# A change to a kernel

A Trainium2 kernel in raw Bass. Each change is traced through the code before it is run; then its result is given, and at the end why.

## The inputs

From the reference program:

~~~python
D_MODEL = 2048
BATCH = 1
SEQ = 512
DEPTH = 1
CHUNK = 64
WINDOW = 128
WINDOW_CHUNKS = WINDOW // CHUNK
ROPE_THETA = 10000.0
EPS = 1e-6
Q_BLOCK = 128
MASK_VALUE = -1e30
A_HEADS = 16
A_KV_HEADS = 2
A_HEAD_DIM = 64
A_WIDTH = A_HEADS * A_HEAD_DIM
B_HEADS = 8
B_Q_LORA = 512
B_KV_LORA = 256
B_NOPE = 128
B_ROPE = 64
B_V = 128
B_WIDTH = B_HEADS * B_V
MIX_WIDTH = A_WIDTH + B_WIDTH
A_Q_COLS = A_WIDTH
A_K_COLS = A_KV_HEADS * A_HEAD_DIM
A_V_COLS = A_KV_HEADS * A_HEAD_DIM
A_G_COLS = A_WIDTH
B_CQ_COLS = B_Q_LORA
B_CKV_COLS = B_KV_LORA
B_KR_COLS = B_ROPE
B_G_COLS = B_WIDTH
IN_COLS = A_Q_COLS + A_K_COLS + A_V_COLS + A_G_COLS + B_CQ_COLS + B_CKV_COLS + B_KR_COLS + B_G_COLS
kernel_name = "hybrid_swa_sink_mla_gated_block"
_drawn_inputs = setup_inputs
def setup_inputs(seed: int = 0) -> dict:
    key = jax.random.key(seed)
    ks = jax.random.split(key, 10)
    f32 = jnp.float32
    x = jax.random.normal(ks[0], (BATCH, SEQ, D_MODEL), f32)
    norm_in_w = 1.0 + 0.02 * jax.random.normal(ks[1], (D_MODEL,), f32)
    w_in = jax.random.normal(ks[2], (D_MODEL, IN_COLS), f32) * D_MODEL ** -0.5
    sinks_a = jax.random.normal(ks[3], (A_HEADS,), f32)
    q_a_norm_w = 1.0 + 0.02 * jax.random.normal(ks[4], (B_Q_LORA,), f32)
    w_q_b = jax.random.normal(ks[5], (B_Q_LORA, B_HEADS * (B_NOPE + B_ROPE)), f32) * B_Q_LORA ** -0.5
    kv_a_norm_w = 1.0 + 0.02 * jax.random.normal(ks[6], (B_KV_LORA,), f32)
    w_kv_b = jax.random.normal(ks[7], (B_KV_LORA, B_HEADS * (B_NOPE + B_V)), f32) * B_KV_LORA ** -0.5
    w_out = jax.random.normal(ks[8], (MIX_WIDTH, D_MODEL), f32) * MIX_WIDTH ** -0.5
    final_norm_w = 1.0 + 0.02 * jax.random.normal(ks[9], (D_MODEL,), f32)
    return {"x": x, "norm_in_w": norm_in_w, "w_in": w_in, "sinks_a": sinks_a,
            "q_a_norm_w": q_a_norm_w, "w_q_b": w_q_b, "kv_a_norm_w": kv_a_norm_w,
            "w_kv_b": w_kv_b, "w_out": w_out, "final_norm_w": final_norm_w}
def setup_inputs(seed=0):
    import zlib
    import numpy as np
    out = dict(_drawn_inputs(seed))
    spreads = {}
    factors = {'norm_in_w': 8.0,
     'sinks_a': 8.0,
     'q_a_norm_w': 8.0,
     'kv_a_norm_w': 8.0,
     'final_norm_w': 2.786}
    for name, (base, spread) in spreads.items():
        noise = np.random.default_rng([zlib.crc32(name.encode()), seed]).standard_normal(out[name].shape)
        drawn = base * np.exp(spread * noise) if base else spread * noise
        out[name] = __import__('jax').numpy.asarray(drawn.astype(out[name].dtype))
    for name, factor in factors.items():
        out[name] = (out[name] * factor).astype(out[name].dtype)
    return out
~~~

## The kernel

This version passes the check below. Parts that the changes do not touch are left out, as marked.

~~~python
from contextlib import ExitStack
import concourse.bass as bass
import numpy as np
from concourse import mybir
ALU = mybir.AluOpType
ACT = mybir.ActivationFunctionType
AX = mybir.AxisListType
F32 = mybir.dt.float32
F32R = mybir.dt.float32r
BF16 = mybir.dt.bfloat16
P = 128
D_MODEL, SEQ = 2048, 512
CHUNK = 64
EPS = 1e-6
MASK_VALUE = -1e30
A_HEADS, A_KV_HEADS, A_DIM = 16, 2, 64
B_HEADS, B_NOPE, B_ROPE, B_V = 8, 128, 64, 128
Q_LORA, KV_LORA = 512, 256
A_SCALE = A_DIM ** -0.5
B_SCALE = (B_NOPE + B_ROPE) ** -0.5
K_IN = D_MODEL // P
TOK = SEQ // P
A_TILES = A_HEADS * A_DIM // P
B_TILES = B_HEADS * B_V // P
MIX_TILES = A_TILES + B_TILES
CQ_T, CKV_T = Q_LORA // P, KV_LORA // P
CE = 1024
# ... lines 28 to 32 left out
PB0 = GT0 + 32
WO0 = PB0 + 12
CHUNKS = WO0 + 32
RAW, HL = 2, 4
AHEAD = 3
T_CQ, T_QA, T_KR, T_GT = 4, 8, 16, 17
T_PB = T_GT + 16
PAIRS = B_HEADS // 2
PB_TILES = 7
A_QUADS, A_CHUNKS = 4, SEQ // CHUNK
AT_SCORES = [{4: 0, 7: 1, 9: 2, 12: 3}] + [{2: 0, 5: 1, 8: 2, 11: 3}] * 3
AT_TRANSPOSE = [{7: 0, 9: 1, 12: 2, 14: 3}] + [{5: 0, 8: 1, 11: 2, 14: 3}] * 3
AT_PV = [{9: 0, 11: 1, 14: 2, 16: 3}] + [{7: 0, 10: 1, 13: 2, 16: 3}] * 3
Q_SPLIT_AT, GATED_AT, LATENT_AT = 13, 1, 11
B_STEPS = ("S0 F S1 L F S2 T0 F S3 T1 F S4 T2 F S5 F T3 S6 F V0 T4 S7 F T5 F T6 F T7 F").split()
T_BANK = (6, 6, 6, 6, 6, 6, 5, 6)
B_PIECES = [((0, (0, 1)),), ((1, (0, 1)),), ((2, (0, 1)),), ((3, (0, 1)),), ((4, (0, 1)),), ((4, (2, 3)),), ((5, (0, 1)),),
            ((5, (2, 3)),), ((6, (0, 1)),), ((6, (2, 3)),), ()]
CHUNK_OF_TILE = [(2, 2, 2, 2, 0, 1, 1)] + [(0, 0, 0, 0, 1, 2, 2)] * 3
TILE_ORDER = [(4, 5, 6, 0, 3, 1, 2)] + [(0, 1, 2, 3, 4, 5, 6)] * 3
TILE_POS = [{j: n for n, j in enumerate(order)} for order in TILE_ORDER]
SPLIT = [{j: n for n, j in enumerate(j for j in order if j != 4)} for order in TILE_ORDER]
B_SPLITS = {1: 0, 2: 1, 3: 2, 4: 3, 8: 5, 10: 6}
B_CHUNKS = {0: 0, 5: 1, 6: 2}
B_ROTARY = {6: 0, 7: 1}
M_AT = {1: 1, 2: 2, 4: 3, 5: 4, 7: 5, 9: 6}
OUT_PIECES = [2, 1, 1, 1, 1, 1, 2, 2, 2, 1, 2]
def build(nc, w_stream, x_t, x_nat, gains, final_w, tables, out):
    with ExitStack() as ctx:
        def sem(name):
            return ctx.enter_context(nc.semaphore(name))
        def bank(name):
            return ctx.enter_context(nc.psum_tensor(name, [P, 512], F32))
        base = (nc.sbuf_base + 31) // 32 * 32
        place = [base]
        def at(name, shape, dt, offset):
            return nc.alloc_sbuf_tensor_at(name, shape, dt, offset=offset)
        def region(nbytes):
            start = place[0]
            place[0] += (nbytes + 31) // 32 * 32
            return start
# ... lines 74 to 76 left out
        KB = 1024
# ... lines 78 to 83 left out
        mixed = at("mixed", [P, MIX_TILES, SEQ], F32, r_mixed)
# ... lines 85 to 104 left out
        gate_tmp = at("gate_tmp", [P, 2, SEQ], F32, r_rot)
        cos_b = [at("cos_b0", [P, SEQ], F32, r_x + 48 * KB), at("cos_b", [P, SEQ], F32, r_rot)]
        sin_b = [at("sin_b0", [P, SEQ], F32, r_x + 50 * KB), at("sin_b", [P, SEQ], F32, r_rot + 2048)]
# ... lines 108 to 117 left out
        t2 = at("t2", [P, SEQ], F32, r_tmp + 2048)
# ... lines 119 to 136 left out
        for par, r in enumerate((r_x, r4)):
# ... lines 138 to 148 left out
        B = [bank(f"bank{i}") for i in range(8)]
        def turned(w):
            u, n = w % 8, P * (w % 4 + 1)
            return B[T_BANK[u]][:, 0:n]
# ... lines 153 to 156 left out
        gains_landed, tables_landed, rot_landed = sem("gains_landed"), sem("tables_landed"), sem("rot_landed")
# ... lines 158 to 160 left out
        proj_done, proj_evac, gate_evac = sem("proj_done"), sem("proj_evac"), sem("gate_evac")
# ... lines 162 to 166 left out
        a_turned, a_pt_hi, a_pt_lo, a_pv, a_out = sem("a_turned"), sem("a_pt_hi"), sem("a_pt_lo"), sem("a_pv"), sem("a_out")
        gate_silu, gated = sem("gate_silu"), sem("gated")
        cqs_split, b_hi, b_lo = sem("cqs_split"), sem("b_hi"), sem("b_lo")
        b_rot_evac, b_rot, b_rot_hi, b_rot_lo = sem("b_rot_evac"), sem("b_rot"), sem("b_rot_hi"), sem("b_rot_lo")
        b_scores, b_max, b_exp, b_recip, b_probs = sem("b_scores"), sem("b_max"), sem("b_exp"), sem("b_recip"), sem("b_probs")
        b_turned, b_pt_hi, b_pt_lo, b_pv, b_out = sem("b_turned"), sem("b_pt_hi"), sem("b_pt_lo"), sem("b_pv"), sem("b_out")
# ... lines 173 to 198 left out
        def _(pool):
            def low_part(c, s):
                pool.wait_ge(w_hi_ready, c + 1)
                pool.tensor_tensor(w_lo[:, s % HL, :], w_raw[:, s % RAW, :], w_hi[:, s % HL, :].bitcast(F32), ALU.subtract)\
                    .then_inc(w_lo_ready, 1)
            def b_tile_low(p, j):
                n, par = 6 * p + SPLIT[p][j], p % 2
                pool.wait_ge(b_hi, n + 1)
                src = b_tmp[:, n % 2, :]
                if j in (1, 2):
                    dst, hi = vb_lo[par][:, 2 * j - 2:2 * j, :], vb_hi[par][:, 2 * j - 2:2 * j, :]
                    src = src.rearrange("p (a b) -> p a b", a=2)
                else:
                    dst, hi = (kn_lo, kn_hi) if j in (0, 3) else (qn_lo, qn_hi)
                    dst, hi = dst[par][:, j in (3, 6), :], hi[par][:, j in (3, 6), :]
                pool.tensor_tensor(dst, src, hi.bitcast(F32), ALU.subtract).then_inc(b_lo, 1)
            def mixed_low(j):
                pool.wait_ge(m_hi, j + 1)
                if j == 6:
                    pool.wait_ge(b_lo, 6 * PAIRS)
                pool.tensor_tensor(mx_lo[j][:, :, :], mixed[:, 2 * j:2 * j + 2, :], mx_hi[j][:, :, :].bitcast(F32), ALU.subtract)\
                    .then_inc(m_lo_pool, 1)
            b_head = PB0 + AHEAD + 3
            pool.wait_ge(w_lo_ready, 1)
            for c in range(1, HL):
                low_part(c, c)
            with pool.Fori(1, b_head // HL) as i:
                for s in range(HL):
                    low_part(HL * i + s, s)
            for c in range(b_head // HL * HL, b_head):
                low_part(c, c)
            for p in range(PAIRS):
                for f in range(len(B_PIECES)):
                    if p < PAIRS - 1:
                        if f in B_SPLITS:
                            b_tile_low(p + 1, B_SPLITS[f])
                        if f in B_CHUNKS:
# ... lines 236 to 250 left out
            with pool.Fori(0, 3) as n:
                for s in range(8):
                    low_part(8 * n + (head + s), head + s)
                    if s == 4:
                        pool.wait_ge(y_landed, 16 * 4)
                        for t in range(TOK):
                            pool.wait_ge(o_squared, 4 * n + (t + 2))
                            cols = bass.ds(SEQ * n, SEQ)
                            pool.tensor_tensor(y[:, t, cols], y[:, t, cols], fw[:, cols], ALU.mult).then_inc(o_gained, 1)
        @block.scalar
        def _(act):
            def high_part(c, s):
                act.wait_ge(w_landed[s % RAW], 8 * (c - s % RAW) + 16)
                if not isinstance(c, int) or c >= HL:
                    act.wait_ge(w_used, c - (HL - 1))
                act.activation(w_hi[:, s % HL, :], w_raw[:, s % RAW, :], ACT.Copy).then_inc(w_hi_ready, 1)
            def x_parts(j):
                act.wait_ge(x_landed[j % 2], 16 * (j // 2 + 1))
                for h in range(2):
                    k = 2 * j + h
                    ins = act.activation(x_hi[:, k, :], xs[:, j % 2, SEQ * h:SEQ * h + SEQ], ACT.Copy, scale=g_in[:, k:k + 1])
                ins.then_inc(x_hi_ready, 1)
                if j >= 3:
                    act.wait_ge(x_summed, j - 2)
                act.activation(acc[:, :] if j == 0 else sq[:, j % 2, :], xs[:, j % 2, :], ACT.Square).then_inc(x_squared, 1)
# ... lines 276 to 279 left out
            def preload(func):
                act.activation(preloaded[:, :], eps[:, :], func)
# ... lines 282 to 291 left out
            def root(n, total, width):
                act.wait_ge(norm_total, n)
                act.wait_ge(consts_set, 1)
                act.activation(t2[:, :], total, ACT.Sqrt, bias=eps[:, :], scale=1.0 / width).then_inc(norm_root, 1)
# ... lines 296 to 313 left out
            def a_split_k(t):
                act.wait_ge(a_scores, 4 * t)
                act.activation(ks_hi[:, CHUNK:], k_dup[:, t // 2, :], ACT.Copy).then_inc(a_kv_hi, 1)
            def a_split_v(t):
                act.wait_ge(a_pv, 4 * t + 1)
                g = t // 2
                act.activation(va[:, :, 0, :], v_f[:, :, 64 * g:64 * g + 64], ACT.Copy).then_inc(a_kv_hi, 1)
            def a_split_q(t):
                act.wait_ge(a_scores, 4 * t)
                for e in range(2):
                    h = slice(64 * e, 64 * e + 64)
                    act.activation(qs[h, :, :, e, :], mixed[h, 2 * t:2 * t + 2, :].rearrange("p m (c q) -> p m c q", q=CHUNK), ACT.Copy)\
                        .then_inc(a_q_hi, 1)
            def a_exps(t, u):
                slot = u % 2
                act.wait_ge(a_turned, A_QUADS * t + u + 1)
                act.wait_ge(a_shift, A_QUADS * t + u + 1)
                st = st_a[:, slot, :, :]
                for k in range(4):
                    act.activation(pa[:, slot, k, :], B[4 + slot][:, P * k:P * k + P], ACT.Exp,
                                   bias=st[:, 1, k:k + 1], scale=A_SCALE, accum_out=st[:, 3, k:k + 1])
                act.activation(st[:, 4, :], st[:, 2, :], ACT.Exp).then_inc(a_exp, 1)
            def a_pt_high(t, u):
                act.wait_ge(a_turned, A_QUADS * t + u + 3)
                act.wait_ge(a_pv, A_QUADS * t + u + 1)
                act.activation(pta_hi[:, :], B[6][:, :], ACT.Copy).then_inc(a_pt_hi, 1)
            def a_low_halves(t, i):
                act.wait_ge(a_pv, A_QUADS * t + i + 2)
                by_head = B[7][:, :].rearrange("p (c m e q) -> p e m c q", c=2, m=2, e=2)
                act.activation(o_low[0:64, :, :, :], by_head[64:128, 0], ACT.Copy)
                act.activation(o_low[64:128, :, :, :], by_head[0:64, 1], ACT.Copy).then_inc(a_low, 1)
# ... lines 345 to 350 left out
            for t in range(4):
                for hf in range(17):
# ... lines 353 to 368 left out
                    if hf == 12 and t == 3:
                        act.wait_ge(w_used, GT0 + 30)
                        act.dma_start(cos_b[0][:, :], tables[:, P:P + SEQ]).then_inc(rot_landed, 16)
                        act.dma_start(sin_b[0][:, :], tables[:, P + SEQ:P + 2 * SEQ]).then_inc(rot_landed, 16)
                if t == 1:
                    a_split_v(2)
                for ct in range(4):
                    act.wait_ge(gate_evac, 4 * t + (TOK + ct + 1))
                    dst = gate_tmp[:, ct, :] if ct < 2 else mixed[:, 2 * t + A_TILES + ct - 2, :]
                    act.activation(dst, dst, ACT.Silu).then_inc(gate_silu, 1)
            def b_rotary_high(p):
                par = p % 2
                act.wait_ge(b_rot, p + 1)
                act.activation(qr[par][0:64, 0, :], t3[0:64, :], ACT.Copy, scale=B_SCALE)
                act.activation(qr[par][64:128, 1, :], t3[64:128, :], ACT.Copy, scale=B_SCALE).then_inc(b_rot_hi, 1)
            def b_tile_high(p, j):
                idx, n = PB_TILES * p + TILE_POS[p][j], 6 * p + SPLIT[p][j]
                par, bk = p % 2, B[idx % 4]
                scale = B_SCALE if j >= 5 else 1.0
                act.wait_ge(proj_done, T_PB + idx + 1)
                if p > 0:
                    act.wait_ge(b_lo, n - 1)
                    act.activation(b_tmp[:, n % 2, :], bk[:, :], ACT.Copy, scale=scale)
                if j in (1, 2):
                    dst, src = vb_hi[par][:, 2 * j - 2:2 * j, :], bk[:, :].rearrange("p (a b) -> p a b", a=2)
                else:
                    dst, src = {0: kn_hi, 3: kn_hi, 5: qn_hi, 6: qn_hi}[j][par][:, {0: 0, 3: 1, 5: 0, 6: 1}[j], :], bk[:, :]
                act.activation(dst, src, ACT.Copy, scale=scale).then_inc(b_hi, 1)
            def b_expo(w):
                u = w % 8
                n = P * (u % 4 + 1)
                act.wait_ge(b_turned, w + 1)
                act.wait_ge(b_max, w + 1)
                act.activation(pb[:, u % 4, 0:n], B[4 + u % 2][:, 0:n], ACT.Exp, bias=st_b[:, u % 4, 0:1],
                               accum_out=st_b[:, u % 4, 2:3]).then_inc(b_exp, 1)
            def b_pt_high(w):
                i = w % 4
                act.wait_ge(b_turned, w + 5)
                if i == 0:
                    act.wait_ge(b_pv, w // 4 + 1)
                act.activation(ptb_hi[:, 0:i + 1, P * i:P * i + P], turned(w).rearrange("p (a b) -> p a b", a=i + 1),
                               ACT.Copy).then_inc(b_pt_hi, 1)
            def mixed_high(j):
                if j == 0:
                    act.wait_ge(lat_lo, 2 + CQ_T)
                elif j < 4 or j == 6:
                    act.wait_ge(b_pv, 7)
                elif j < 6:
                    act.wait_ge(proj_done, T_PB + PAIRS * PB_TILES)
                elif j == 7:
                    act.wait_ge(b_pv, 9)
                if j >= 4:
                    act.wait_ge(b_out, 2 * (j - 4) + 3)
                act.activation(mx_hi[j][:, :, :], mixed[:, 2 * j:2 * j + 2, :], ACT.Copy).then_inc(m_hi, 1)
            act.wait_ge(w_used, PB0)
            b_tile_high(0, 5)
            b_rotary_high(0)
# ... lines 426 to 428 left out
            for j in (0, 3):
                b_tile_high(0, j)
            preload(ACT.Exp)
            for j in (1, 2):
                b_tile_high(0, j)
            high_part(PB0 + AHEAD + 2, PB0 + AHEAD + 2)
            act.wait_ge(gated, 8)
            act.dma_start(cos_b[1][:, :], tables[:, P:P + SEQ]).then_inc(rot_landed, 16)
            act.dma_start(sin_b[1][:, :], tables[:, P + SEQ:P + 2 * SEQ]).then_inc(rot_landed, 16)
            for p in range(PAIRS):
                f = 0
                for step in B_STEPS:
                    w = 8 * p + (int(step[1]) if step[0] in "ST" else 0)
                    if step[0] == "S":
                        b_expo(w)
                    elif step[0] == "T":
                        b_pt_high(w)
                    elif step[0] == "F":
                        if p < PAIRS - 1:
                            if f == 8:
                                b_rotary_high(p + 1)
                            if f in B_SPLITS:
                                b_tile_high(p + 1, B_SPLITS[f])
                            if f in B_CHUNKS:
                                c = PB0 + 3 * (p + 1) + B_CHUNKS[f] + AHEAD
                                high_part(c, c)
# ... lines 455 to 471 left out
            def out_squares(n):
                for t in range(TOK):
                    act.wait_ge(o_evac, 4 * n + (t + 5))
                    act.wait_ge(o_squared, 4 * n + (t + 1))
                    act.activation(junk[:, :], y[:, t, bass.ds(SEQ * n, SEQ)], ACT.Square, accum_out=sumsq[:, t, bass.ds(n, 1)]).then_inc(o_squared, 1)
# ... lines 477 to 498 left out
        def _(dve):
# ... lines 500 to 537 left out
            def rotate_terms(src, cos, sin, count, evac=proj_evac):
                dve.tensor_tensor(t1[:, :], src[:, :], cos[:, :], ALU.mult)
                for q in range(4):
                    o = q ^ 1
                    ins = dve.tensor_tensor(t2[32 * q:32 * q + 32, :], src[32 * o:32 * o + 32, :], sin[32 * q:32 * q + 32, :], ALU.mult)
                ins.then_inc(evac, 1)
                dve.wait_ge(evac, count)
# ... lines 545 to 600 left out
            def a_maxima(t, u):
                slot, n = u % 2, A_QUADS * t + u
                st = st_a[:, slot, :, :]
                of_quad = bass.ds(4 * t, 4)
                dve.wait_ge(a_scores, n + 1)
                dve.reduce_max(st[:, 0, :], B[4 + slot][:, :].rearrange("p (a b) -> p a b", a=4), AX.X).then_inc(a_max, 1)
                dve.wait_ge(a_max, 2 * n + 1)
                dve.scalar_tensor_tensor(out=st[:, 1, :], in0=st[:, 0, :], scalar=-A_SCALE, op0=ALU.mult,
                                         in1=neg_sinks[:, of_quad], op1=ALU.min).then_inc(a_max, 1)
                dve.wait_ge(a_max, 2 * n + 2)
                dve.tensor_tensor(st[:, 2, :], st[:, 1, :], sinks[:, of_quad], ALU.add).then_inc(a_shift, 1)
            def a_normalise(t, u):
                slot, n = u % 2, A_QUADS * t + u
                st = st_a[:, slot, :, :]
                dve.wait_ge(a_exp, n + 3)
                dve.tensor_tensor(st[:, 5, :], st[:, 3, :], st[:, 4, :], ALU.add).then_inc(a_recip, 1)
                dve.wait_ge(a_recip, 2 * n + 1)
                dve.reciprocal(st[:, 5, :], st[:, 5, :]).then_inc(a_recip, 1)
                dve.wait_ge(a_recip, 2 * n + 2)
                dve.tensor_tensor(pa[:, slot, :, :], pa[:, slot, :, :], st[:, 5, :].unsqueeze(2).to_broadcast([P, 4, P]), ALU.mult)\
                    .then_inc(a_probs, 1)
            def a_pt_low(t, u):
                dve.wait_ge(a_pt_hi, A_QUADS * t + u + 1)
                dve.tensor_tensor(pta_lo[:, :], B[6][:, :], pta_hi[:, :].bitcast(F32), ALU.subtract).then_inc(a_pt_lo, 1)
            def a_take(t, i):
                dve.wait_ge(a_low, A_QUADS * t + i + 1)
                by_head = B[7][:, :].rearrange("p (c m e q) -> p e m c q", c=2, m=2, e=2)
                for e in range(2):
                    h = slice(64 * e, 64 * e + 64)
                    out_e = mixed[h, bass.ds(2 * t, 2), P * i:P * i + P].rearrange("p m (c q) -> p m c q", c=2)
                    ins = dve.tensor_tensor(out_e, by_head[h, e], o_low[h, :, :, :], ALU.add)
                ins.then_inc(a_out, 1)
            dve.wait_ge(rotated, 10)
            dve.tensor_copy(kr_hi[:, :], t3[:, :]).then_inc(lat_hi, 1)
            dve.wait_ge(lat_hi, 2)
            dve.tensor_tensor(kr_lo[:, :], t3[:, :], kr_hi[:, :].bitcast(F32), ALU.subtract).then_inc(lat_lo, 1)
            def a_split_k(t):
                dve.wait_ge(a_kv_hi, t + 1)
                dve.tensor_tensor(ks_lo[:, CHUNK:], k_dup[:, t // 2, :], ks_hi[:, CHUNK:].bitcast(F32), ALU.subtract).then_inc(a_kv_lo, 1)
            def a_split_v(t):
                dve.wait_ge(a_kv_hi, t + 2)
                g = t // 2
                dve.tensor_tensor(va[:, :, 1, :], v_f[:, :, 64 * g:64 * g + 64], va[:, :, 0, :].bitcast(F32), ALU.subtract)\
                    .then_inc(a_kv_lo, 1)
            def a_split_q(t):
                for e in range(2):
                    h, o = slice(64 * e, 64 * e + 64), slice(64 - 64 * e, 128 - 64 * e)
                    dve.wait_ge(a_q_hi, 2 * t + e + 1)
                    ins = dve.tensor_tensor(qs[o, :, :, e, :], mixed[h, 2 * t:2 * t + 2, :].rearrange("p m (c q) -> p m c q", q=CHUNK),
                                            qs[h, :, :, e, :].bitcast(F32), ALU.subtract)
                ins.then_inc(a_q_lo, 1)
            def gate(t):
                for ct in range(2):
                    dve.wait_ge(gate_silu, 4 * t + ct + 1)
                    dve.wait_ge(a_out, 4 * t + 5)
                    dve.tensor_tensor(mixed[:, 2 * t + ct, :], mixed[:, 2 * t + ct, :], gate_tmp[:, ct, :], ALU.mult).then_inc(gated, 1)
            a_split_k(0)
            a_split_q(0)
            for t in range(4):
                last = None
                for hf in range(17):
                    if hf == GATED_AT and t > 0:
                        gate(t - 1)
                    if last is not None and (hf in AT_TRANSPOSE[t] or hf - 2 in AT_SCORES[t] or hf in AT_SCORES[t]):
                        a_normalise(t, last)
                        last = None
                    if hf in AT_TRANSPOSE[t]:
                        a_pt_low(t, AT_TRANSPOSE[t][hf])
                    if hf in AT_PV[t] and hf < 16:
                        a_take(t, AT_PV[t][hf])
# ... lines 671 to 683 left out
                for ct in range(4):
                    dve.wait_ge(proj_done, 4 * t + (T_GT + ct + 1))
                    if ct < 2 and t > 0:
                        dve.wait_ge(gated, 2 * t)
                    dst = gate_tmp[:, ct, :] if ct < 2 else mixed[:, 2 * t + A_TILES + ct - 2, :]
                    dve.tensor_tensor(dst, B[ct][:, :], rstd[:, :], ALU.mult).then_inc(gate_evac, 1)
                    if ct == 1:
                        a_take(t, AT_PV[t][16])
            def b_rotary(p, part):
                if part == 0:
                    bk, own = B[(PB_TILES * p + TILE_POS[p][4]) % 4], min(p, 1)
                    dve.wait_ge(proj_done, T_PB + PB_TILES * p + TILE_POS[p][4] + 1)
                    dve.wait_ge(rot_landed, 32 * own + 32)
                    if p > 0:
                        dve.wait_ge(b_rot_lo, p)
                    dve.tensor_tensor(t1[:, :], bk[:, :], cos_b[own][:, :], ALU.mult)
                    for q in range(4):
                        o = q ^ 1
                        ins = dve.tensor_tensor(t2[32 * q:32 * q + 32, :], bk[32 * o:32 * o + 32, :], sin_b[own][32 * q:32 * q + 32, :], ALU.mult)
                    ins.then_inc(b_rot_evac, 1)
                else:
                    dve.wait_ge(b_rot_evac, p + 1)
                    dve.tensor_tensor(t3[:, :], t1[:, :], t2[:, :], ALU.add).then_inc(b_rot, 1)
            def b_tile_low(j):
                par, bk = 0, B[TILE_POS[0][j] % 4]
                dve.wait_ge(b_hi, SPLIT[0][j] + 1)
                if j >= 5:
                    hi, lo = qn_hi[0][:, j - 5, :], qn_lo[0][:, j - 5, :]
                    dve.scalar_tensor_tensor(out=lo, in0=bk[:, :], scalar=B_SCALE, op0=ALU.mult, in1=hi.bitcast(F32), op1=ALU.subtract)\
                        .then_inc(b_lo, 1)
                    return
                if j in (1, 2):
                    dst, hi, src = vb_lo[par][:, 2 * j - 2:2 * j, :], vb_hi[par][:, 2 * j - 2:2 * j, :], bk[:, :].rearrange("p (a b) -> p a b", a=2)
                else:
                    dst, hi, src = kn_lo[par][:, j // 3, :], kn_hi[par][:, j // 3, :], bk[:, :]
                dve.tensor_tensor(dst, src, hi.bitcast(F32), ALU.subtract).then_inc(b_lo, 1)
            def b_rotary_low(p):
                par = p % 2
                dve.wait_ge(b_rot_hi, p + 1)
                dve.scalar_tensor_tensor(out=qr[par][64:128, 0, :], in0=t3[0:64, :], scalar=B_SCALE, op0=ALU.mult,
                                         in1=qr[par][0:64, 0, :].bitcast(F32), op1=ALU.subtract)
                dve.scalar_tensor_tensor(out=qr[par][0:64, 1, :], in0=t3[64:128, :], scalar=B_SCALE, op0=ALU.mult,
                                         in1=qr[par][64:128, 1, :].bitcast(F32), op1=ALU.subtract).then_inc(b_rot_lo, 1)
            def b_maxima(w):
                u = w % 8
                n = P * (u % 4 + 1)
                dve.wait_ge(b_scores, w + 1)
                dve.reduce_max(st_b[:, u % 4, 0:1], B[4 + u % 2][:, 0:n], AX.X, negate=True).then_inc(b_max, 1)
            def b_normalise(w):
                u = w % 8
                n = P * (u % 4 + 1)
                dve.wait_ge(b_exp, w + 3)
                dve.reciprocal(st_b[:, u % 4, 3:4], st_b[:, u % 4, 2:3]).then_inc(b_recip, 1)
                dve.wait_ge(b_recip, w + 1)
                dve.tensor_scalar(pb[:, u % 4, 0:n], pb[:, u % 4, 0:n], st_b[:, u % 4, 3:4], None, ALU.mult).then_inc(b_probs, 1)
            def b_pt_low(w):
                i = w % 4
                dve.wait_ge(b_pt_hi, w + 1)
                dve.tensor_tensor(ptb_lo[:, 0:i + 1, P * i:P * i + P], turned(w).rearrange("p (a b) -> p a b", a=i + 1),
                                  ptb_hi[:, 0:i + 1, P * i:P * i + P].bitcast(F32), ALU.subtract).then_inc(b_pt_lo, 1)
            def b_take(head):
                dve.wait_ge(b_pv, head + 2)
                m = mixed[:, A_TILES + head, :]
                dve.tensor_tensor(m, B[7][:, :], m, ALU.mult).then_inc(b_out, 1)
            for part in range(2):
                b_rotary(0, part)
            b_tile_low(5)
            b_rotary_low(0)
            b_tile_low(6)
            gate(3)
            for j in (0, 3, 1, 2):
                b_tile_low(j)
            dve.wait_ge(gate_silu, 16)
            for p in range(PAIRS):
                f, late = 0, None
                for step in B_STEPS:
# ... lines 760 to 773 left out
                    elif step == "L":
                        if p > 0:
                            b_take(2 * p - 1)
                        continue
                    else:
                        if p < PAIRS - 1:
                            if f in B_ROTARY:
                                b_rotary(p + 1, B_ROTARY[f])
                            if f == 8:
                                b_rotary_low(p + 1)
                        if f == 9:
                            b_take(2 * p)
                        f += 1
                    if late is not None:
                        b_normalise(late)
                        late = None
            b_take(B_HEADS - 1)
            dve.wait_ge(m_hi, 8)
            dve.tensor_tensor(mx_lo[7][:, :, :], mixed[:, 14:16, :], mx_hi[7][:, :, :].bitcast(F32), ALU.subtract).then_inc(m_lo, 1)
            dve.wait_ge(y0_landed, 16)
            def residual(n, t):
                dve.wait_ge(o_done, 4 * n + (t + 1))
                ys = y[:, t, bass.ds(SEQ * n, SEQ)]
                dve.tensor_tensor(ys, B[t][:, :], ys, ALU.add).then_inc(o_evac, 1)
# ... lines 798 to 803 left out
            for t in range(TOK):
# ... lines 805 to 813 left out
                ys = y[:, t, 2 * SEQ:3 * SEQ]
                dve.tensor_scalar(ys, ys, fin[:, t, 2:3], None, ALU.mult).then_inc(o_scaled, 1)
        @block.tensor
        def _(pe):
            def three(dst, ah, al, bh, bl, start, stop, frees_chunk=False):
                ins = pe.matmul(dst, ah, bh, start=start, stop=False)
                if frees_chunk:
                    ins.then_inc(w_used, 1)
                pe.matmul(dst, al, bh, start=False, stop=False)
                return pe.matmul(dst, ah, bl, start=False, stop=stop)
            def columns(s, banks, tiles, ks, frees_chunk, width=SEQ):
                for ct in tiles:
                    for n, k in enumerate(ks):
                        o = width * n + P * ct
                        ins = three(B[banks[ct]][:, :], w_hi[:, s % HL, o:o + P], w_lo[:, s % HL, o:o + P],
                                    x_hi[:, k, :], x_lo[:, k, :], k == 0, k == K_IN - 1, frees_chunk and ct == tiles[0] and n == 0)
                    if ks[-1] == K_IN - 1:
                        ins.then_inc(proj_done, 1)
# ... lines 832 to 900 left out
            def a_transpose(t, u):
                slot = u % 2
                pe.wait_ge(a_probs, A_QUADS * t + u + 1)
                pe.wait_ge(a_pt_lo, A_QUADS * t + u + 1)
                for k in range(4):
                    ins = pe.transpose(B[6][:, P * k:P * k + P], pa[:, slot, k, :], ident[:, :])
                ins.then_inc(a_turned, 1)
            def a_product(t, i):
                pe.wait_ge(a_pt_lo, A_QUADS * t + i + 2)
                pe.wait_ge(a_out, A_QUADS * t + i + 1)
                if i == 0:
                    pe.wait_ge(a_kv_lo, t // 2 * 2 + 2)
                for c in range(2):
                    v, of_chunk = va[:, 2 * i + c, :, :].rearrange("p a b -> p (a b)"), slice(2 * P * c, 2 * P * c + 2 * P)
                    pe.matmul(B[7][:, of_chunk], v, pta_hi[:, of_chunk], start=c == 0, stop=False)
                    ins = pe.matmul(B[7][:, of_chunk], v, pta_lo[:, of_chunk], start=False, stop=c == 1)
                ins.then_inc(a_pv, 1)
# ... lines 918 to 937 left out
                a_product(t, AT_PV[t][16])
            def bank_free(idx):
                if idx < 4:
                    pe.wait_ge(gate_evac, 4 * 4 + idx + 1)
                    return
                p, pos = divmod(idx - 4, PB_TILES)
                j = TILE_ORDER[p][pos]
                if j == 4:
                    pe.wait_ge(b_rot_evac, p + 1)
                elif p == 0:
                    pe.wait_ge(b_lo, SPLIT[0][j] + 1)
                else:
                    pe.wait_ge(b_hi, 6 * p + SPLIT[p][j] + 1)
            def b_project(p, j, ks):
                idx = PB_TILES * p + TILE_POS[p][j]
                bk = B[idx % 4]
                c = PB0 + 3 * p + CHUNK_OF_TILE[p][j]
                slot = c % HL
                last = ks[-1] == (CKV_T if j < 4 else CQ_T) - 1
                if ks[0] == 0:
                    bank_free(idx)
                    pe.wait_ge(w_lo_ready, c + 1)
                if j in (1, 2):
                    for tt in range(2):
                        tok = 2 * (j - 1) + tt
                        for k in ks:
                            o = 512 + 256 * k
                            ins = three(bk[:, 256 * tt:256 * tt + 256], ckv_hi[:, k, P * tok:P * tok + P], ckv_lo[:, k, P * tok:P * tok + P],
                                        w_hi[:, slot, o:o + 256], w_lo[:, slot, o:o + 256], k == 0, k == CKV_T - 1)
                else:
                    rhs_hi, rhs_lo = (ckv_hi, ckv_lo) if j < 4 else (cqs_hi, cqs_lo)
                    step = P if j == 4 else 2 * P
                    for k in ks:
                        o = step * k + (P if j in (3, 6) else 0)
                        if p == 0 and j == 4:
                            pe.wait_ge(lat_lo, 3 + k)
                        ins = three(bk[:, :], w_hi[:, slot, o:o + P], w_lo[:, slot, o:o + P], rhs_hi[:, k, :], rhs_lo[:, k, :],
                                    k == 0, last and k == ks[-1], k == 0 and j in (0, 4, 5))
                if last:
                    ins.then_inc(proj_done, 1)
            def b_score(w):
                h, i, par = w % 8 // 4, w % 4, w // 8 % 2
                n = P * (i + 1)
                pe.wait_ge(b_exp, w + 1)
                if w % 8 == 1 and w > 1:
                    pe.wait_ge(b_pt_lo, w - 1)
                if i == 0:
                    pe.wait_ge(b_rot_lo, w // 8 + 1)
                    pe.wait_ge(b_lo, 3 + h if w < 8 else 6 * (w // 8) + 5 + h)
                dst = B[4 + w % 2][:, 0:n]
                q = slice(P * i, P * i + P)
                pe.matmul(dst, qr[par][:, h, q], kr_hi[:, 0:n], start=True, stop=False)
                pe.matmul(dst, qr[par][:, h, q], kr_lo[:, 0:n], start=False, stop=False)
                three(dst, qn_hi[par][:, h, q], qn_lo[par][:, h, q], kn_hi[par][:, h, 0:n], kn_lo[par][:, h, 0:n], False, False)
                pe.matmul(B[4 + w % 2][:, n - CHUNK:n], ident_bf[:, :], mask_bf[:, 1, 0, :], start=False, stop=True).then_inc(b_scores, 1)
            def b_transpose(w):
                pe.wait_ge(b_probs, w + 1)
                if w % 8 == 7:
                    pe.wait_ge(b_pt_lo, w)
                elif w % 8 == 6:
                    pe.wait_ge(b_exp, w + 4)
                else:
                    pe.wait_ge(b_pt_lo, w + 1)
                for kt in range(w % 4 + 1):
                    ins = pe.transpose(turned(w)[:, P * kt:P * kt + P], pb[:, w % 4, P * kt:P * kt + P], ident[:, :])
                ins.then_inc(b_turned, 1)
            def b_product(head):
                h, par = head % 2, head // 2 % 2
                pe.wait_ge(b_pt_lo, 4 * head + 5)
                pe.wait_ge(b_out, head + 1)
                if head == 0:
                    pe.wait_ge(a_out, 17)
                    pe.wait_ge(b_lo, 6)
                for kt in range(TOK):
                    v = slice(P * h, P * h + P)
                    ins = three(B[7][:, P * kt:SEQ], vb_hi[par][:, kt, v], vb_lo[par][:, kt, v],
                                ptb_hi[:, kt, P * kt:SEQ], ptb_lo[:, kt, P * kt:SEQ], kt == 0, kt == TOK - 1)
                ins.then_inc(b_pv, 1)
            def mixed_split(s):
                if s < 7:
                    pe.wait_ge(m_lo_pool, s + 1)
                else:
                    pe.wait_ge(m_lo, 1)
            def out_rows(n, s, t, frees_chunk):
                slot = (WO0 + s) % HL
                for kk in range(2):
                    ins = three(B[t][:, :], mx_hi[s][:, kk, P * t:P * t + P], mx_lo[s][:, kk, P * t:P * t + P],
                                w_hi[:, slot, SEQ * kk:SEQ * kk + SEQ], w_lo[:, slot, SEQ * kk:SEQ * kk + SEQ],
                                s == 0 and kk == 0, s == 7 and kk == 1, frees_chunk and kk == 0)
                if s == 7:
                    ins.then_inc(o_done, 1)
            for j in TILE_ORDER[0]:
                b_project(0, j, (0, 1) if j < 4 else (0, 1, 2, 3))
            for p in range(PAIRS):
                f = 0
                for step in B_STEPS:
                    if step[0] == "S":
                        b_score(8 * p + int(step[1]))
# ... lines 1036 to 1038 left out
                        b_product(2 * p)
                    elif step == "L":
                        if p > 0:
                            b_product(2 * p - 1)
                    else:
                        if p < PAIRS - 1:
                            if p == 0 and f == 0:
                                pe.wait_ge(b_lo, 6)
                            for j, ks in B_PIECES[f]:
                                b_project(p + 1, j, ks)
                        else:
                            done = sum(OUT_PIECES[:f])
                            for piece in range(done, done + OUT_PIECES[f]):
# ... lines 1052 to 1060 left out
            def out_chunks(n, chunks):
                for s in chunks:
                    pe.wait_ge(w_lo_ready, 8 * n + (WO0 + s + 1))
                    mixed_split(s)
                    for t in range(TOK):
                        if s == 0:
                            pe.wait_ge(o_evac, 4 * n + (t + 1))
                        out_rows(n, s, t, t == 0)
# ... lines 1069 to 1077 left out
def laid_out_weights(w_in, w_q_b, w_kv_b, w_out):
    def cols(*parts):
        return np.concatenate(parts, axis=1)
    def chunked(w, ks):
        k, c = w.shape
        return w.reshape(k // (P * ks), ks, P, c).transpose(0, 2, 1, 3).reshape(-1, P, ks * c)
# ... lines 1084 to 1086 left out
    stream = [chunked(cols(a_k, a_v, b_ckv), 2), chunked(b_cq, 2), chunked(a_q[:, 0:SEQ], 2), chunked(a_q[:, SEQ:], 2),
              chunked(cols(b_kr, b_kr), 8)]
# ... lines 1089 to 1094 left out
    for p in range(B_HEADS // 2):
        h = slice(2 * p, 2 * p + 2)
        kn = chunked(kv[:, h, :B_NOPE].reshape(KV_LORA, -1), 2)
        v = chunked(kv[:, h, B_NOPE:].reshape(KV_LORA, -1), 2)
        qn = chunked(q[:, h, :B_NOPE].reshape(Q_LORA, -1), 4)
        qr = chunked(q[:, h, B_NOPE:].reshape(Q_LORA, -1), 4)
        parts = [np.concatenate([kn, v], axis=2), np.concatenate([qr, pad], axis=2), qn]
        stream += parts[1:] + parts[:1] if p == 0 else parts
    for n in range(4):
        stream.append(chunked(w_out[:, SEQ * n:SEQ * n + SEQ], 2))
    stream = np.concatenate(stream, axis=0)
    assert stream.shape == (CHUNKS, P, CE)
    return np.ascontiguousarray(stream)
def rotary_tables():
    half = A_DIM // 2
    inv_freq = np.float32(1) / (np.float32(10000.0) ** (np.arange(0, A_DIM, 2, dtype=np.float32) / np.float32(A_DIM)))
    ang = np.arange(SEQ, dtype=np.float32)[None, :] * inv_freq.astype(np.float32)[:, None]
    cos, sin = np.cos(ang.astype(np.float64)), np.sin(ang.astype(np.float64))
    assert half == 32 and A_DIM == B_ROPE
    cos = np.concatenate([cos] * 4, axis=0)
    sin = np.concatenate([-sin, sin] * 2, axis=0)
    return np.ascontiguousarray(np.concatenate([np.eye(P), cos, sin], axis=1).astype(np.float32))
def kernel(x, norm_in_w, w_in, sinks_a, q_a_norm_w, w_q_b, kv_a_norm_w, w_kv_b, w_out, final_norm_w):
# ... lines 1118 to 1132 left out
    args = [nc.dram_tensor(name, a.shape, mybir.dt.from_np(a.dtype), kind="ExternalInput").ap() for name, a in arrays.items()]
    args.append(nc.dram_tensor("out", (1, SEQ, D_MODEL), F32, kind="ExternalOutput").ap())
# ... lines 1135 to 1138 left out
~~~

## The check

Each version is built for the chip and then run in the instruction-level simulator with its race detector on. The run must end, and the outputs must be finite and agree with the reference within bounds. A version can fail by a data race, a semaphore race, a deadlock, NaN or inf, wrong values, a read of memory that it has not written, or a refusal by the build. The simulator fills memory that was never written with NaN and refuses most reads of bytes that still belong to an earlier tile.

## Change 1, to the kernel above

~~~diff
--- before.py
+++ after.py
@@ -44,17 +44,18 @@
 AT_TRANSPOSE = [{7: 0, 9: 1, 12: 2, 14: 3}] + [{5: 0, 8: 1, 11: 2, 14: 3}] * 3
 AT_PV = [{9: 0, 11: 1, 14: 2, 16: 3}] + [{7: 0, 10: 1, 13: 2, 16: 3}] * 3
 Q_SPLIT_AT, GATED_AT, LATENT_AT = 13, 1, 11
-B_STEPS = ("S0 F S1 L F S2 T0 F S3 T1 F S4 T2 F S5 F T3 S6 F V0 T4 S7 F T5 F T6 F T7 F").split()
-T_BANK = (6, 6, 6, 6, 6, 6, 5, 6)
-B_PIECES = [((0, (0, 1)),), ((1, (0, 1)),), ((2, (0, 1)),), ((3, (0, 1)),), ((4, (0, 1)),), ((4, (2, 3)),), ((5, (0, 1)),),
-            ((5, (2, 3)),), ((6, (0, 1)),), ((6, (2, 3)),), ()]
-CHUNK_OF_TILE = [(2, 2, 2, 2, 0, 1, 1)] + [(0, 0, 0, 0, 1, 2, 2)] * 3
-TILE_ORDER = [(4, 5, 6, 0, 3, 1, 2)] + [(0, 1, 2, 3, 4, 5, 6)] * 3
-TILE_POS = [{j: n for n, j in enumerate(order)} for order in TILE_ORDER]
-SPLIT = [{j: n for n, j in enumerate(j for j in order if j != 4)} for order in TILE_ORDER]
-B_SPLITS = {1: 0, 2: 1, 3: 2, 4: 3, 8: 5, 10: 6}
-B_CHUNKS = {0: 0, 5: 1, 6: 2}
-B_ROTARY = {6: 0, 7: 1}
+B_STEPS = ("S0 F S1 L F S2 T0 F S3 T1 F S4 T2 F S5 T3 F S6 F V0 T4 S7 F T5 F T6 F T7 F").split()
+B_PIECES = [((4, (0, 1)),), ((4, (2, 3)),), ((5, (0, 1)),), ((5, (2, 3)),), ((6, (0, 1)),), ((6, (2, 3)),), ((0, (0, 1)),),
+            ((3, (0, 1)),), ((1, (0, 1)),), ((2, (0, 1)),), ()]
+CHUNK_OF_TILE = (2, 2, 2, 2, 0, 1, 1)
+TILE_ORDER = (4, 5, 6, 0, 3, 1, 2)
+TILE_POS = {j: n for n, j in enumerate(TILE_ORDER)}
+SPLIT = {j: n for n, j in enumerate(j for j in TILE_ORDER if j != 4)}
+B_SPLITS = {4: 5, 6: 6, 7: 0, 8: 3, 9: 1, 10: 2}
+B_CHUNKS = {1: 0, 3: 1, 6: 2}
+B_ROTARY = {2: (0,), 3: (1,), 4: (2,), 5: (3, 4), 6: (5,)}
+B_ROTARY_HIGH, B_ROTARY_LOW = 7, 8
+T_BANK = (6, 6, 7, 6, 6, 6, 5, 6)
 M_AT = {1: 1, 2: 2, 4: 3, 5: 4, 7: 5, 9: 6}
 OUT_PIECES = [2, 1, 1, 1, 1, 1, 2, 2, 2, 1, 2]
 def build(nc, w_stream, x_t, x_nat, gains, final_w, tables, out):
@@ -202,7 +203,7 @@
                 pool.tensor_tensor(w_lo[:, s % HL, :], w_raw[:, s % RAW, :], w_hi[:, s % HL, :].bitcast(F32), ALU.subtract)\
                     .then_inc(w_lo_ready, 1)
             def b_tile_low(p, j):
-                n, par = 6 * p + SPLIT[p][j], p % 2
+                n, par = 6 * p + SPLIT[j], p % 2
                 pool.wait_ge(b_hi, n + 1)
                 src = b_tmp[:, n % 2, :]
                 if j in (1, 2):
@@ -222,10 +223,15 @@
             pool.wait_ge(w_lo_ready, 1)
             for c in range(1, HL):
                 low_part(c, c)
-            with pool.Fori(1, b_head // HL) as i:
+            with pool.Fori(1, (b_head - 1) // HL) as i:
                 for s in range(HL):
                     low_part(HL * i + s, s)
-            for c in range(b_head // HL * HL, b_head):
+            for c in range((b_head - 1) // HL * HL, b_head):
+                if c == b_head - 1:
+                    for ct in range(2):
+                        pool.wait_ge(gate_silu, 12 + ct + 1)
+                        pool.wait_ge(a_out, 12 + 5)
+                        pool.tensor_tensor(mixed[:, 6 + ct, :], mixed[:, 6 + ct, :], gate_tmp[:, ct, :], ALU.mult).then_inc(gated, 1)
                 low_part(c, c)
             for p in range(PAIRS):
                 for f in range(len(B_PIECES)):
@@ -382,7 +388,7 @@
                 act.activation(qr[par][0:64, 0, :], t3[0:64, :], ACT.Copy, scale=B_SCALE)
                 act.activation(qr[par][64:128, 1, :], t3[64:128, :], ACT.Copy, scale=B_SCALE).then_inc(b_rot_hi, 1)
             def b_tile_high(p, j):
-                idx, n = PB_TILES * p + TILE_POS[p][j], 6 * p + SPLIT[p][j]
+                idx, n = PB_TILES * p + TILE_POS[j], 6 * p + SPLIT[j]
                 par, bk = p % 2, B[idx % 4]
                 scale = B_SCALE if j >= 5 else 1.0
                 act.wait_ge(proj_done, T_PB + idx + 1)
@@ -432,9 +438,6 @@
             for j in (1, 2):
                 b_tile_high(0, j)
             high_part(PB0 + AHEAD + 2, PB0 + AHEAD + 2)
-            act.wait_ge(gated, 8)
-            act.dma_start(cos_b[1][:, :], tables[:, P:P + SEQ]).then_inc(rot_landed, 16)
-            act.dma_start(sin_b[1][:, :], tables[:, P + SEQ:P + 2 * SEQ]).then_inc(rot_landed, 16)
             for p in range(PAIRS):
                 f = 0
                 for step in B_STEPS:
@@ -444,8 +447,12 @@
                     elif step[0] == "T":
                         b_pt_high(w)
                     elif step[0] == "F":
+                        if p == 0 and f == 1:
+                            act.wait_ge(gated, 8)
+                            act.dma_start(cos_b[1][:, :], tables[:, P:P + SEQ]).then_inc(rot_landed, 16)
+                            act.dma_start(sin_b[1][:, :], tables[:, P + SEQ:P + 2 * SEQ]).then_inc(rot_landed, 16)
                         if p < PAIRS - 1:
-                            if f == 8:
+                            if f == B_ROTARY_HIGH:
                                 b_rotary_high(p + 1)
                             if f in B_SPLITS:
                                 b_tile_high(p + 1, B_SPLITS[f])
@@ -661,7 +668,8 @@
                 for hf in range(17):
                     if hf == GATED_AT and t > 0:
                         gate(t - 1)
-                    if last is not None and (hf in AT_TRANSPOSE[t] or hf - 2 in AT_SCORES[t] or hf in AT_SCORES[t]):
+                    before_split = hf == Q_SPLIT_AT and t < 3
+                    if last is not None and (before_split or hf in AT_TRANSPOSE[t] or hf - 2 in AT_SCORES[t] or hf in AT_SCORES[t]):
                         a_normalise(t, last)
                         last = None
                     if hf in AT_TRANSPOSE[t]:
@@ -690,23 +698,25 @@
                     if ct == 1:
                         a_take(t, AT_PV[t][16])
             def b_rotary(p, part):
+                bk, own = B[(PB_TILES * p + TILE_POS[4]) % 4], min(p, 1)
                 if part == 0:
-                    bk, own = B[(PB_TILES * p + TILE_POS[p][4]) % 4], min(p, 1)
-                    dve.wait_ge(proj_done, T_PB + PB_TILES * p + TILE_POS[p][4] + 1)
+                    dve.wait_ge(proj_done, T_PB + PB_TILES * p + TILE_POS[4] + 1)
                     dve.wait_ge(rot_landed, 32 * own + 32)
                     if p > 0:
                         dve.wait_ge(b_rot_lo, p)
                     dve.tensor_tensor(t1[:, :], bk[:, :], cos_b[own][:, :], ALU.mult)
-                    for q in range(4):
-                        o = q ^ 1
-                        ins = dve.tensor_tensor(t2[32 * q:32 * q + 32, :], bk[32 * o:32 * o + 32, :], sin_b[own][32 * q:32 * q + 32, :], ALU.mult)
-                    ins.then_inc(b_rot_evac, 1)
+                elif part <= 4:
+                    q = part - 1
+                    o = q ^ 1
+                    ins = dve.tensor_tensor(t2[32 * q:32 * q + 32, :], bk[32 * o:32 * o + 32, :], sin_b[own][32 * q:32 * q + 32, :], ALU.mult)
+                    if part == 4:
+                        ins.then_inc(b_rot_evac, 1)
                 else:
                     dve.wait_ge(b_rot_evac, p + 1)
                     dve.tensor_tensor(t3[:, :], t1[:, :], t2[:, :], ALU.add).then_inc(b_rot, 1)
             def b_tile_low(j):
-                par, bk = 0, B[TILE_POS[0][j] % 4]
-                dve.wait_ge(b_hi, SPLIT[0][j] + 1)
+                par, bk = 0, B[TILE_POS[j] % 4]
+                dve.wait_ge(b_hi, SPLIT[j] + 1)
                 if j >= 5:
                     hi, lo = qn_hi[0][:, j - 5, :], qn_lo[0][:, j - 5, :]
                     dve.scalar_tensor_tensor(out=lo, in0=bk[:, :], scalar=B_SCALE, op0=ALU.mult, in1=hi.bitcast(F32), op1=ALU.subtract)\
@@ -745,12 +755,11 @@
                 dve.wait_ge(b_pv, head + 2)
                 m = mixed[:, A_TILES + head, :]
                 dve.tensor_tensor(m, B[7][:, :], m, ALU.mult).then_inc(b_out, 1)
-            for part in range(2):
+            for part in range(6):
                 b_rotary(0, part)
             b_tile_low(5)
             b_rotary_low(0)
             b_tile_low(6)
-            gate(3)
             for j in (0, 3, 1, 2):
                 b_tile_low(j)
             dve.wait_ge(gate_silu, 16)
@@ -777,9 +786,9 @@
                         continue
                     else:
                         if p < PAIRS - 1:
-                            if f in B_ROTARY:
-                                b_rotary(p + 1, B_ROTARY[f])
-                            if f == 8:
+                            for part in B_ROTARY.get(f, ()):
+                                b_rotary(p + 1, part)
+                            if f == B_ROTARY_LOW:
                                 b_rotary_low(p + 1)
                         if f == 9:
                             b_take(2 * p)
@@ -941,17 +950,17 @@
                     pe.wait_ge(gate_evac, 4 * 4 + idx + 1)
                     return
                 p, pos = divmod(idx - 4, PB_TILES)
-                j = TILE_ORDER[p][pos]
+                j = TILE_ORDER[pos]
                 if j == 4:
                     pe.wait_ge(b_rot_evac, p + 1)
                 elif p == 0:
-                    pe.wait_ge(b_lo, SPLIT[0][j] + 1)
+                    pe.wait_ge(b_lo, SPLIT[j] + 1)
                 else:
-                    pe.wait_ge(b_hi, 6 * p + SPLIT[p][j] + 1)
+                    pe.wait_ge(b_hi, 6 * p + SPLIT[j] + 1)
             def b_project(p, j, ks):
-                idx = PB_TILES * p + TILE_POS[p][j]
+                idx = PB_TILES * p + TILE_POS[j]
                 bk = B[idx % 4]
-                c = PB0 + 3 * p + CHUNK_OF_TILE[p][j]
+                c = PB0 + 3 * p + CHUNK_OF_TILE[j]
                 slot = c % HL
                 last = ks[-1] == (CKV_T if j < 4 else CQ_T) - 1
                 if ks[0] == 0:
@@ -983,7 +992,7 @@
                     pe.wait_ge(b_pt_lo, w - 1)
                 if i == 0:
                     pe.wait_ge(b_rot_lo, w // 8 + 1)
-                    pe.wait_ge(b_lo, 3 + h if w < 8 else 6 * (w // 8) + 5 + h)
+                    pe.wait_ge(b_lo, 6 * (w // 8) + 3 + h)
                 dst = B[4 + w % 2][:, 0:n]
                 q = slice(P * i, P * i + P)
                 pe.matmul(dst, qr[par][:, h, q], kr_hi[:, 0:n], start=True, stop=False)
@@ -992,10 +1001,13 @@
                 pe.matmul(B[4 + w % 2][:, n - CHUNK:n], ident_bf[:, :], mask_bf[:, 1, 0, :], start=False, stop=True).then_inc(b_scores, 1)
             def b_transpose(w):
                 pe.wait_ge(b_probs, w + 1)
-                if w % 8 == 7:
+                if T_BANK[w % 8] == 5:
+                    pe.wait_ge(b_exp, w + 4)
+                elif T_BANK[w % 8] == 7:
+                    pe.wait_ge(b_out, w // 4 + 1)
+                    pe.wait_ge(a_out, 17)
+                elif w > 0 and T_BANK[(w - 1) % 8] != 6:
                     pe.wait_ge(b_pt_lo, w)
-                elif w % 8 == 6:
-                    pe.wait_ge(b_exp, w + 4)
                 else:
                     pe.wait_ge(b_pt_lo, w + 1)
                 for kt in range(w % 4 + 1):
@@ -1005,9 +1017,8 @@
                 h, par = head % 2, head // 2 % 2
                 pe.wait_ge(b_pt_lo, 4 * head + 5)
                 pe.wait_ge(b_out, head + 1)
-                if head == 0:
-                    pe.wait_ge(a_out, 17)
-                    pe.wait_ge(b_lo, 6)
+                if head % 2 == 0:
+                    pe.wait_ge(b_lo, 6 * (head // 2) + 6)
                 for kt in range(TOK):
                     v = slice(P * h, P * h + P)
                     ins = three(B[7][:, P * kt:SEQ], vb_hi[par][:, kt, v], vb_lo[par][:, kt, v],
@@ -1026,7 +1037,7 @@
                                 s == 0 and kk == 0, s == 7 and kk == 1, frees_chunk and kk == 0)
                 if s == 7:
                     ins.then_inc(o_done, 1)
-            for j in TILE_ORDER[0]:
+            for j in TILE_ORDER:
                 b_project(0, j, (0, 1) if j < 4 else (0, 1, 2, 3))
             for p in range(PAIRS):
                 f = 0
@@ -1042,7 +1053,7 @@
                             b_product(2 * p - 1)
                     else:
                         if p < PAIRS - 1:
-                            if p == 0 and f == 0:
+                            if p == 0 and f == 2:
                                 pe.wait_ge(b_lo, 6)
                             for j, ks in B_PIECES[f]:
                                 b_project(p + 1, j, ks)
@@ -1099,7 +1110,7 @@
         qn = chunked(q[:, h, :B_NOPE].reshape(Q_LORA, -1), 4)
         qr = chunked(q[:, h, B_NOPE:].reshape(Q_LORA, -1), 4)
         parts = [np.concatenate([kn, v], axis=2), np.concatenate([qr, pad], axis=2), qn]
-        stream += parts[1:] + parts[:1] if p == 0 else parts
+        stream += parts[1:] + parts[:1]
     for n in range(4):
         stream.append(chunked(w_out[:, SEQ * n:SEQ * n + SEQ], 2))
     stream = np.concatenate(stream, axis=0)
~~~

### Trace

1. Hunks in order.
- Constants: `B_STEPS` moves T3 before F5. Tile order becomes (4,5,6,0,3,1,2) for every pair. There are new F slots for pieces, splits, chunks and rotary parts. `T_BANK[2]` becomes 7.
- Pool: index change; the Fori bound and tail; `gate(3)` moves here (mixed tiles 6 and 7, `gate_tmp`, `gated`).
- Act: index change; the `gated` wait and the `cos_b[1]`/`sin_b[1]` DMAs move to p 0, f 1; the rotary-high slot moves.
- Vector: earlier `a_normalise`; rotary cut into six parts (`t1`, `t2`, `t3`); `gate(3)` removed.
- PE: `bank_free`, `b_project`, `b_lo` counts in `b_score`, waits in `b_transpose` and `b_product`, and the `b_lo` 6 wait moved to f 2.
- Host: weight stream order.

2. Tables. The steps hold eleven F, and `B_PIECES` has eleven entries. TILE_POS = {4:0,5:1,6:2,0:3,3:4,1:5,2:6}. SPLIT = {5:0,6:1,0:2,3:3,1:4,2:5}. Chunks: tile 4 uses chunk 0, tiles 5 and 6 chunk 1, tiles 0–3 chunk 2. The host now appends `parts[1:] + parts[:1]`, that is qr, qn, kn+v, which matches. `w_used` increments sit on tiles 4, 5 and 0, each the first user of its chunk.

3. Do high parts still find free slots? In pair p the chunk is c = PB0+3p+6+k, waiting `w_used` ≥ c-3. For k=0 at f1 that is PB0+3p+3, met by tile 4 at F0. For k=1 at f3 it is met by tile 5 at F2. For k=2 at f6 it is met by tile 0's first matmul in F6, which itself needs chunk PB0+3p+5, made a pair earlier (or by `high_part(PB0 + AHEAD + 2, ...)` for p=0). No cycle.

4. Projection banks. Pair 1: idx 7 waits for tile 0 of pair 0 (`b_lo` ≥ 3); idx 8, 9 and 10 wait ≥ 4, 5 and 6; idx 11 (tile 3) waits `b_rot_evac` ≥ 2; idx 12 waits `b_hi` ≥ 7 (tile 5). Tile 3 is at f7 and rotary part 4, which increments, is at f5. In the last projected pair the same offsets hold with `b_hi` counts. Each wait names the tile four positions earlier in the same bank.

5. `b_lo` has two incrementers: Vector for six, then Pool. Can Pool's first increment mix with Vector's sixth? `act.wait_ge(b_lo, n - 1)` with n=6 asks only for 5. The moved `pe.wait_ge(b_lo, 6)` at f2 precedes `b_project(1, 5, ...)`; its `proj_done` gates `b_tile_high(1,5)` and so Pool's `b_hi` 7. F0 and F1 project only tile 4, which feeds no `b_lo`. The increments stay ordered.

6. Score waits: w=0 needs tiles 5 and 0, so ≥ 3; h=1 adds tiles 6 and 3, so ≥ 4; pair 2 needs 15 and 16. All follow the split order. V tiles are now last: `pe.wait_ge(b_lo, 6 * (head // 2) + 6)` covers them on each even head, and the odd head follows on the same PE queue.

7. T2 in bank 7. Bases follow from the waits: `b_out` starts at 1, `b_pt_lo` at 1, `b_exp` at 2, `b_pv` at 1. For w=8p+2, `b_out` ≥ 2p+1 means `b_take(2p-1)` has read bank 7; PE reaches L (product 2p-1) before T2. For p=0, `a_out` ≥ 17 means every A take has read it, which also replaces the wait removed from `b_product`. The next write of bank 7 is V0, waiting `b_pt_lo` ≥ 8p+5, so the lows of w=8p..8p+3 are done, and the one of w=8p+2 has read it. The width is 384 fp32, inside one bank. `start=kt == 0` then covers all 512 columns, and the Trainium skill's PSUM page says such a matmul clears the bank's bits and overwrites, so transposed data does not leak into the product.

8. The other transpose waits. u=3: the preceding bank is 7, so `b_pt_lo` ≥ w, lows through u=1, the last user of bank 6. u=4: lows through 3. u=6: bank 5, `b_exp` ≥ w+4 covers exp 7, and S7 precedes T6. u=7: lows through 5. Next u=0: lows through 7. S1 of the next pair waits `b_pt_lo` ≥ w-1, which is the low of u=6, freeing bank 5.

9. Does T3 one F earlier block? PE T3 needs probs 3. Vector's branches for S and T are left out, but the printed tail runs `b_normalise(late)` after a following step, so 3 is normalised around T1. S5 needs exp 3 only; exp 5 needs T1. Nothing PE has yet to issue is needed.

10. Pool gate. Tail: `(b_head - 1) // HL * HL` to `b_head` covers every chunk left by the shortened Fori, whichever residue. The gate waits `gate_silu` 13 and 14 and `a_out` 17. Could `gated` mix between Vector's six and Pool's two? Vector waits `gated` ≥ 6 (t=3, ct 0) before the take that makes `a_out` 17, so Pool's increments come after. Operands are SBUF fp32, legal on Pool. Pool needs high parts only through PB0+4 first; Act reaches its `gated` wait at f1 after all prologue high parts, so there is no cycle.

11. Did moving the gate drop an order for `rot_landed`? Formerly `gated` 8 also implied that Vector had passed its 32 wait. Now it does not directly, since Pool makes the last two increments. However, Act runs `b_rotary_high(0)` first, which waits `b_rot` ≥ 1, incremented after Vector's `rot_landed` 32 wait. The second pair of DMAs still cannot satisfy that wait. The `gate_tmp` bytes under `cos_b[1]`/`sin_b[1]` have been read by `gated` 8. Vector's wait for 64 at f2 follows Act's f1.

12. Rotary parts: `t1` at f2, `t2` quarters at f3–f5, `t3` at f6 after `b_rot_evac`. The earlier reader of `t3` is finished by `b_rot_lo` ≥ p. High at f7 waits `b_rot`; low at f8 waits `b_rot_hi`. `t1` precedes the incremented `t2` instruction on Vector, a strict FIFO queue per the Trainium skill's tensor engine page.

13. Operand buffers. Pair p+1 writes the parity of pair p-1. `vb` is written at f9 and f10, after Act's T0 waited `b_pv` ≥ 2p+1, so product 2p-1 has ended. `qn` is written at f4 (formerly f8), after pair p-1's scores were all consumed by exps. For pair 1 the r4 region's earlier tenants are in left-out allocation lines; nothing between f4 and f8 of pair 0 visibly reads such a tenant. `b_tmp` slots wait `b_lo` ≥ n-1.

14. `before_split` changes only t=0: quad 3 is normalised at hf 13 rather than 14. Vector then waits for exp 3, whose needs are `a_shift` (Vector, issued earlier) and `a_turned` of quad 1. Act's steps around it are left out; its printed `a_split_q` waits on scores only.

15. Weighing. The riskiest access is T2 into bank 7, closed by `pe.wait_ge(b_out, w // 4 + 1)` with `a_out` 17, and by V0's `b_pt_lo` wait. The next is `b_lo`, closed by the wait at f2. No fault is met in printed lines; the remaining doubt is aliasing in r4 and the unprinted Act and Vector steps. The forecast is a pass.

Verdict before the run: it passes the check (chance of passing: 84 in 100).

### Result

The version passed the check. It also gave the right result on a Trainium2 chip.

## Why change 1 passed

A near version deadlocked:

~~~text
DeadlockException: Deadlock detected!
simulate(): machine quiescent with 36 timeline(s) still parked — deadlock:
  core 0 I-2130: parked on SemWait { wait: SyncWait { sync_type: semaphore, id: 159, ant_name: Some("b_exp"), wait_mode: sem_ge_imm, wait_value: Some(5), wait_reg: None }, receive_overhead_ns: 7 }
  core 0 I-253: parked on SemWait { wait: SyncWait { sync_type: semaphore, id: 102, ant_name: Some("w_hi_ready"), wait_mode: sem_ge_imm, wait_value: Some(73), wait_reg: None }, receive_overhead_ns: 35 }
[cut]
~~~

From that version to this one:

~~~diff
--- before.py
+++ after.py
@@ -224,8 +224,8 @@
             for c in range(1, HL):
                 low_part(c, c)
-            with pool.Fori(1, b_head // HL) as i:
+            with pool.Fori(1, (b_head - 1) // HL) as i:
                 for s in range(HL):
                     low_part(HL * i + s, s)
-            for c in range(b_head // HL * HL, b_head):
+            for c in range((b_head - 1) // HL * HL, b_head):
                 if c == b_head - 1:
                     for ct in range(2):
~~~

The weak point is Pool's new gate, which runs only inside the unrolled tail, at `if c == b_head - 1:`. By the stream counts (four groups of 8 chunks, 2 for `cols(b_kr, b_kr)`, then `GT0 + 32`), PB0 is 66 and `b_head` is 72.

The near version looped `pool.Fori(1, b_head // HL)`, that is 1 to 17, chunks 4 to 71. Its tail was `range(72, 72)`, which is empty, so neither gate multiply was emitted and `gated` stayed at 6. Act then likely parks at p 0, f 1 on `act.wait_ge(gated, 8)`, ahead of its high part for chunk 72.

Pool's wait for `w_hi_ready` 73 is exactly `c + 1` for chunk 72. `b_exp` 5 is the count left by the exp of w=2, which Act never reaches; the parked reader is likely `b_normalise(2)`.

With `(b_head - 1) // HL * HL` the tail is 68 to 71 and always holds `b_head - 1`, so `gated` reaches 8. The rule comes from the code. The kernel before the change also had an empty tail, harmless because Vector ran `gate(3)`.

The trace in hindsight. The forecast was right. Step 10 decided it: "covers every chunk left by the shortened Fori, whichever residue" is true, 68 to 71 here, and contains the guarded chunk 71. It did not work out the residue, nor say that the old bounds would drop the gate; step 15 ranked the bank 7 transpose as riskiest instead.

Step 3 rests on the unprinted starting count of `w_used`. Steps 9 and 14 rest partly on left-out Vector and Act steps, and step 13 on left-out allocation lines. The pass settles the doubts over r4 aliasing and the unprinted steps for the simulator; the result reports a right answer on the chip too.

To carry over. When work is put under a condition on one index inside the unrolled tail of a loop, compute the tail's bounds with the real trip count and check that the index is in it, since a tail that was harmlessly empty drops the work and the semaphore increments with it.
